# A change to a kernel

A Trainium2 kernel in Tile for eight cores. Each change is traced through the code before it is run; then its result is given, and at the end why.

## The inputs

From the reference program:

~~~python
D_MODEL = 1024
BATCH = 1
SEQ = 256
DEPTH = 2
NORM_EPS = 1e-6
D_FF = 2816
CONV_CH = 1024
CONV_WIDTH = 31
SSM_D_INNER = 1024
SSM_HEAD_DIM = 64
SSM_HEADS = SSM_D_INNER // SSM_HEAD_DIM
SSM_GROUPS = 2
SSM_STATE = 128
SSM_CONV_WIDTH = 4
SSM_CHUNK = 128
SSM_XBC = SSM_D_INNER + 2 * SSM_GROUPS * SSM_STATE
HYB_IN_COLS = 2 * CONV_CH + SSM_D_INNER + SSM_XBC + SSM_HEADS
HYB_MIX_WIDTH = CONV_CH + SSM_D_INNER
ATTN_HEAD_DIM = 64
ATTN_HEADS = 8
DILATED_PATTERNS = ((128, 1), (512, 4), (2048, 16))
ATTN_GROUPS = len(DILATED_PATTERNS)
ATTN_BLOCK = 128
ATTN_QKV_COLS = 3 * ATTN_GROUPS * ATTN_HEADS * ATTN_HEAD_DIM
ATTN_OUT_WIDTH = ATTN_HEADS * ATTN_HEAD_DIM
N_EVEN = (DEPTH + 1) // 2
N_ODD = DEPTH // 2
kernel_name = 'hybrid_conv_ssd_dilated_attn_macaron'
_drawn_inputs = setup_float32
def setup_float32(seed: int = 0) -> dict:
    key = jax.random.key(0)
    ks = jax.random.split(key, 20)
    def normal(k, shape, scale):
        return jax.random.normal(k, shape, jnp.float32) * scale
    x = normal(ks[0], (BATCH, SEQ, D_MODEL), 1.0)
    norm_g = 1.0 + normal(ks[1], (DEPTH, 6, D_MODEL), 0.05)
    ffn_w1 = normal(ks[2], (DEPTH, 2, D_MODEL, 2 * D_FF), D_MODEL ** -0.5)
    ffn_w2 = normal(ks[3], (DEPTH, 2, D_FF, D_MODEL), D_FF ** -0.5)
    hyb_w_in = normal(ks[4], (N_EVEN, D_MODEL, HYB_IN_COLS), D_MODEL ** -0.5)
    conv_dw_w = normal(ks[5], (N_EVEN, CONV_WIDTH, CONV_CH), CONV_WIDTH ** -0.5)
    conv_dw_b = normal(ks[6], (N_EVEN, CONV_CH), 0.02)
    conv_ln_g = 1.0 + normal(ks[7], (N_EVEN, CONV_CH), 0.05)
    conv_ln_b = normal(ks[8], (N_EVEN, CONV_CH), 0.02)
    ssm_conv_w = normal(ks[9], (N_EVEN, SSM_CONV_WIDTH, SSM_XBC), SSM_CONV_WIDTH ** -0.5)
    ssm_conv_b = normal(ks[10], (N_EVEN, SSM_XBC), 0.02)
    dt0 = jnp.exp(jax.random.uniform(ks[11], (N_EVEN, SSM_HEADS), jnp.float32, math.log(1e-3), math.log(1e-1)))
    ssm_dt_bias = dt0 + jnp.log(-jnp.expm1(-dt0))
    ssm_a_log = jnp.log(jax.random.uniform(ks[12], (N_EVEN, SSM_HEADS), jnp.float32, 1.0, 16.0))
    ssm_d = 1.0 + normal(ks[13], (N_EVEN, SSM_HEADS), 0.1)
    ssm_norm_g = 1.0 + normal(ks[14], (N_EVEN, SSM_D_INNER), 0.05)
    hyb_w_out = normal(ks[15], (N_EVEN, HYB_MIX_WIDTH, D_MODEL), HYB_MIX_WIDTH ** -0.5)
    attn_w_qkv = normal(ks[16], (N_ODD, D_MODEL, ATTN_QKV_COLS), D_MODEL ** -0.5)
    attn_w_o = normal(ks[17], (N_ODD, ATTN_OUT_WIDTH, D_MODEL), ATTN_OUT_WIDTH ** -0.5)
    return {'x': x, 'norm_g': norm_g, 'ffn_w1': ffn_w1, 'ffn_w2': ffn_w2, 'hyb_w_in': hyb_w_in, 'conv_dw_w': conv_dw_w, 'conv_dw_b': conv_dw_b, 'conv_ln_g': conv_ln_g, 'conv_ln_b': conv_ln_b, 'ssm_conv_w': ssm_conv_w, 'ssm_conv_b': ssm_conv_b, 'ssm_dt_bias': ssm_dt_bias, 'ssm_a_log': ssm_a_log, 'ssm_d': ssm_d, 'ssm_norm_g': ssm_norm_g, 'hyb_w_out': hyb_w_out, 'attn_w_qkv': attn_w_qkv, 'attn_w_o': attn_w_o}
def setup_float32(seed=0):
    import zlib
    import numpy as np
    out = dict(_drawn_inputs(seed))
    spreads = {}
    factors = {'conv_ln_b': 5.765, 'ssm_conv_b': 2.676}
    for name, (base, spread) in spreads.items():
        noise = np.random.default_rng([zlib.crc32(name.encode()), seed]).standard_normal(out[name].shape)
        drawn = base * np.exp(spread * noise) if base else spread * noise
        out[name] = jnp.asarray(drawn.astype(out[name].dtype))
    for name, factor in factors.items():
        out[name] = (out[name] * factor).astype(out[name].dtype)
    return out
def setup_inputs():
    return {k: jnp.asarray(v).astype(jnp.bfloat16) for k, v in setup_float32(0).items()}
~~~

## The kernel

This version passes the check below. Parts that the changes do not touch are left out, as marked.

~~~python
import ml_dtypes
import numpy as np
import concourse.bass as bass
from concourse import mybir
BF = mybir.dt.bfloat16
F32 = mybir.dt.float32
I32 = mybir.dt.int32
ALU = mybir.AluOpType
AF = mybir.ActivationFunctionType
ADD, MUL, SUB, MAX, MIN = ALU.add, ALU.mult, ALU.subtract, ALU.max, ALU.min
NC = 8
EPS = 1e-6
D = 1024
FF = 352
MT = ((0, 128), (128, 128), (256, 96))
MM = 58
NEG = -30000.0
RS_K2 = 3.8930598920142656e37
RS_P = -3.3325839350971465
RS_Q = 4.988771757030694
RS_S = 2.3490202534985943e18
ALL = ("core_a", "core_b", "hbm")
def input_shard_spec():
    return {
        "ffn_w2": (None, None, ALL, None),
        "conv_dw_w": (None, None, ALL),
        "conv_dw_b": (None, ALL),
        "ssm_dt_bias": (None, ALL),
        "ssm_a_log": (None, ALL),
        "ssm_d": (None, ALL),
    }
# ... lines 32 to 34 left out
    ident = np.eye(128, dtype=np.float32).astype(bf)
# ... lines 36 to 46 left out
def kernel(tc, ins, outs):
# ... lines 48 to 50 left out
    d_um = nc.inline_tensor(um_np, name="c_um")
    d_bias = nc.inline_tensor(bias_np, name="c_bias")
    pid = nc.sync.partition_id()
    grp = pid // 4
    V, S, P, G = nc.vector, nc.scalar, nc.tensor, nc.gpsimd
# ... lines 56 to 60 left out
    ):
        def gate(dma, inst):
            if inst is not None:
                tc.add_manual_dep(
                    dma.ins, inst.ins.name,
                    mybir.DependencyInfo(mybir.DependencyClass.Sync, mybir.DependencyReason.DATA),
                    reason="load pacing",
                )
        bank_of = [0]
        def psg(shape, dt=F32):
            return pp.tile(shape, dt, name="g", tag=f"g{bank_of[0]}", bufs=4)
        bank_of = [0]
        def psg(shape, dt=F32):
            return pp.tile(shape, dt, name="g", tag=f"g{bank_of[0]}", bufs=4)
        w1, w2 = {}, {}
        clock = [0.0]
        dma_free = [0.0]
        load_q = []
        def load_now(o, i_, inst=None):
            gate(nc.sync.dma_start(out=o, in_=i_), inst)
        def pump(inst):
            while load_q and dma_free[0] <= clock[0]:
                o, i_, ns, k_ = load_q.pop(0)
                load_now(o, i_, inst)
                dma_free[0] = max(dma_free[0], clock[0] - 500) + ns * (1.0 if k_ == "w_in" else 1.2)
        def need(*tiles):
            last = max([k for k, q in enumerate(load_q) if q[3] in tiles], default=-1)
            for _ in range(last + 1):
                o, i_, ns, _ = load_q.pop(0)
                load_now(o, i_)
                dma_free[0] = max(dma_free[0], clock[0]) + ns
        def w1_chunks(l, i):
            wg = cp.tile([128, 8, FF], BF, name=f"w1g{l}{i}", tag="w1g", bufs=2)
            wu = cp.tile([128, 8, FF], BF, name=f"w1u{l}{i}", tag="w1u", bufs=2)
            w1[l, i] = (wg, wu)
            out = []
            for w, off in ((wg, 0), (wu, 2816)):
                for q in range(2):
                    src = ins["ffn_w1"][l, i // 2, q * 512:(q + 1) * 512, bass.ds(pid * FF + off, FF)]
                    out.append((w[:, q * 4:(q + 1) * 4, :], src.rearrange("(k p) n -> p k n", p=128), 1060, f"w1{'u' if off else 'g'}{l}{i}"))
            return out
        def w2_chunks(l, i):
            w = cp.tile([128, 3, D], BF, name=f"w2{l}{i}", tag="w2", bufs=2)
            w2[l, i] = w
            return [(w[0:n, k, :], ins["ffn_w2"][l, i // 2, o:o + n, :], 750, f"w2{l}{i}") for k, (o, n) in enumerate(MT)]
        x = ins["x"]
        ident = cp.tile([128, 128], BF, name="ident")
        xt = [tp.tile([128, D], BF, name=f"xt{h}", tag="B2", bufs=3) for h in range(2)]
        grow = cp.tile([120, 128], BF, name="grow")
        xo = cp.tile([32, D], BF, name="xo")
        prow = cp.tile([47, 128], BF, name="prow")
        um = cp.tile([128, 256], F32, name="um")
        hp = cp.tile([2, 2], BF, name="hp")
        dsk = cp.tile([128, 1], BF, name="dsk")
# ... lines 115 to 121 left out
        load_now(*ch[2][:2])
        load_now(*ch[3][:2])
        w_in = cp.tile([128, 8, 6, 128], BF, name="w_in")
        w_dt = cp.tile([128, 8, 2], BF, name="w_dt")
        def col(off, n):
            return ins["hyb_w_in"][0, :, bass.ds(off, n)].rearrange("(k p) n -> p k n", p=128)
        xbc_off = (pid * 128, grp * 128 + 1024, grp * 128 + 1280)
        for c_ in w2_chunks(0, 0):
            load_now(*c_[:2])
        for h in range(2):
            nc.sync.dma_start(out=xo[16 * h:16 * h + 16, :], in_=x[0, bass.ds(pid * 16 + 128 * h, 16), :])
        load_now(w_in[:, :, 3, :], col(pid * 128 + 1024, 128))
        nc.sync.dma_start(out=prow[0:31, :], in_=ins["conv_dw_w"][0])
        nc.sync.dma_start(out=prow[31:32, :], in_=ins["conv_dw_b"][:, :])
        for j, off in enumerate(xbc_off):
            nc.sync.dma_start(out=prow[32 + 4 * j:36 + 4 * j, :], in_=ins["ssm_conv_w"][0, :, bass.ds(off, 128)])
            nc.sync.dma_start(out=prow[44 + j:45 + j, :], in_=ins["ssm_conv_b"][:, bass.ds(off, 128)])
        r0 = 96
        for nm in ("conv_ln_g", "conv_ln_b", "ssm_norm_g"):
            nc.sync.dma_start(out=grow[r0:r0 + 8, :], in_=ins[nm][0].rearrange("(c p) -> c p", p=128))
            r0 += 8
        nc.sync.dma_start(out=w_dt[:], in_=col(pid * 2 + 4608, 2))
        nc.sync.dma_start(out=um[:], in_=d_um[:, :])
        nc.sync.dma_start(out=hp[:, 0:1], in_=ins["ssm_dt_bias"].rearrange("o h -> h o"))
        nc.sync.dma_start(out=hp[:, 1:2], in_=ins["ssm_a_log"].rearrange("o h -> h o"))
        for h in range(2):
            nc.sync.dma_start(out=dsk[64 * h:64 * h + 64, :], in_=ins["ssm_d"][0:1, h:h + 1].to_broadcast([64, 1]))
        for j, off in ((4, pid * 128), (0, xbc_off[0] + 3072), (1, xbc_off[1] + 3072), (2, xbc_off[2] + 3072), (5, pid * 128 + 2048)):
            load_q.append((w_in[:, :, j, :], col(off, 128), 1450, "w_in"))
        S.preload_act_table_set("silu_and_others")
        ones_mean = cp.tile([128, 128], BF, name="ones_mean")
        V.memset(ones_mean[:], 1.0 / D)
        eps_row = cp.tile([1, 128], F32, name="eps_row")
        V.memset(eps_row[:], EPS)
        one_row = cp.tile([1, 128], F32, name="one_row")
        V.memset(one_row[:], 1.0)
        vbuf = cp.tile([128, 30 + 256], BF, name="vbuf")
        V.memset(vbuf[:, 0:30], 0.0)
        xbuf = cp.tile([128, 3, 3 + 256], BF, name="xbuf")
        V.memset(xbuf[:, :, 0:3], 0.0)
        xact = cp.tile([128, 3, 256], BF, name="xact")
        state = cp.tile([128, 128], BF, name="state")
        q0p = cp.tile([128, 2, 2, 128], BF, name="q0p")
        V.memset(q0p[:].rearrange("p a b c -> p (a b c)"), 0.0)
        q2t = cp.tile([64, 256], BF, name="q2t")
        k01 = cp.tile([128, 256], BF, name="k01")
        k2t = cp.tile([64, 256], BF, name="k2t")
        vtok = cp.tile([128, 2, 192], BF, name="vtok")
        def rsqrt(ps, n, out):
            tg = (lambda s: dict(tag="F", bufs=9)) if n == 128 else (lambda s: dict(tag=s, bufs=3))
            u = tp.tile([128, n], F32, name="rq_u", **tg("rq_u"))
            V.tensor_scalar(u[:].bitcast(I32), ps.bitcast(I32), 1, 0x3FFFFFFF, op0=ALU.logical_shift_right, op1=ALU.bitwise_xor)
            a = tp.tile([128, n], F32, name="rq_a", **tg("rq_a"))
            V.scalar_tensor_tensor(a[:], u[:], RS_K2, u[:], op0=MUL, op1=MUL)
            us = tp.tile([128, n], F32, name="rq_s", **tg("rq_s"))
            V.tensor_scalar(us[:], u[:], RS_S, None, op0=MUL)
            b = tp.tile([128, n], F32, name="rq_b", **tg("rq_b"))
            V.tensor_tensor(b[:], a[:], ps, op=MUL)
            c = tp.tile([128, n], F32, name="rq_c", **tg("rq_c"))
            V.scalar_tensor_tensor(c[:], b[:], RS_P, b[:], op0=ADD, op1=MUL)
            V.scalar_tensor_tensor(out, c[:], RS_Q, us[:], op0=ADD, op1=MUL)
        def mean_sq(st, sq_of, eps_rhs):
            P.matmul(st, lhsT=eps_row[:], rhs=eps_rhs, start=True, stop=False)
            for c in range(8):
                P.matmul(st, lhsT=ones_mean[:], rhs=sq_of(c), start=False, stop=(c == 7))
        def bc_tok(ap8, n=16):
            return ap8.unsqueeze(2).to_broadcast([128, 8, n])
        def bc_c(ap16):
            return ap16.unsqueeze(1).to_broadcast([128, 8, 16])
        def tailbank():
            return psg([128, 160])
        warm = cp.tile([128, 128], BF, name="warm")
        V.memset(warm[:], 0.0)
        wps = psg([128, 128])
        for _ in range(36):
            P.matmul(wps[:], lhsT=warm[:], rhs=warm[:], start=True, stop=True)
        gps = psg([128, 120], BF)
        P.transpose(gps[:, 0:96], grow[0:96, :], ident[0:96, 0:96])
        gT = cp.tile([128, 96], F32, name="gT")
        V.tensor_copy(gT[:], gps[:, 0:96])
        idf = cp.tile([128, 128], F32, name="idf")
        V.tensor_copy(idf[:], ident[:])
        rhs_of, r2_of, hres, ss, hg_of = [None] * 2, [None] * 2, [None] * 2, [None] * 2, [None] * 2
        r2_at = [0.0, 0.0]
        def gain(l, i, half=False):
            k = (l * 6 + i) * 8
            return (gH if half else gT)[:, k:k + 8]
        pairs = {(0, 0): ((0, 1, True), (0, 2)), (0, 1): ((0, 3), (0, 4)), (0, 2): ((0, 5, True), (1, 0)),
                 (1, 0): ((1, 1, True), (1, 2)), (1, 1): ((1, 3), (1, 4)), (1, 2): ((1, 5, True), None)}
        gidx = {k: j for j, k in enumerate(pairs)}
        gH = cp.tile([128, 96], F32, name="gH")
        gP = cp.tile([128, 5, 8], F32, name="gP")
        ss0 = cp.tile([1, 32], F32, name="ss0")
        h0 = [cp.tile([128, 8, 16], F32, name=f"h0{H}") for H in range(2)]
        def first_norm(H):
            junk = tp.tile([128, D], BF, name="junk", tag="B2", bufs=3)
            ssq = tp.tile([128, 1], F32, name="ssq")
            S.activation(junk[:], xt[H][:], AF.Square, accum_out=ssq[:])
            xp = psg([128, 8, 128], BF)
            u0 = cp.tile([128, 8, 128], BF, name=f"u0{H}")
            for c in range(8):
                P.transpose(xp[:, c, :], xt[H][:, c * 128:(c + 1) * 128], ident[:])
            for q in range(2):
                V.tensor_tensor(u0[:, 4 * q:4 * q + 4, :], xp[:, 4 * q:4 * q + 4, :], gT[:, 4 * q:4 * q + 4].unsqueeze(2).to_broadcast([128, 4, 128]), op=MUL)
            rhs_of[H] = lambda c, u0=u0: u0[:, c, :]
            yield 500, 1600
            ms = tp.tile([128, 1], F32, name="ms")
            V.tensor_scalar(ms[:], ssq[:], 1.0 / D, EPS, op0=MUL, op1=ADD)
            rt = tp.tile([128, 1], F32, name="rt")
            rsqrt(ms[:], 1, rt[:])
            rb_ = tp.tile([128, 128], F32, name="rtb", tag="F", bufs=9)
            V.tensor_copy(rb_[:], rt[:].to_broadcast([128, 128]))
            yield 0, 1200
            pr = psg([128, 128])
            P.matmul(pr[:], lhsT=rb_[:], rhs=idf[:], start=True, stop=True)
            r2 = cp.tile([128, 128], F32, name=f"r20{H}")
            V.tensor_copy(r2[:], pr[:])
            r2_of[H] = r2[:]
            yield 250, 0
        def own_tokens():
            V.tensor_scalar(gH[:], gT[:], 0.5, None, op0=MUL)
            for j, (a_, b_) in enumerate(pairs.values()):
                if b_ is not None:
                    V.tensor_tensor(gP[:, j, :], gain(*a_), gain(*b_), op=MUL)
            xop = psg([128, 8, 32], BF)
            for c in range(8):
                P.transpose(xop[:, c, :], xo[:, c * 128:(c + 1) * 128], ident[0:32, 0:32])
            sqo = tp.tile([128, 8, 32], BF, name="sqo", tag="B2", bufs=3)
            S.activation(sqo[:], xop[:], AF.Square)
            for H in range(2):
                V.tensor_copy(h0[H][:], xop[:, :, 16 * H:16 * H + 16])
                hres[H] = h0[H]
                hg = tp.tile([128, 8, 16], F32, name="hg", bufs=4)
                G.tensor_tensor(hg[:], h0[H][:], bc_tok(gain(0, 2)), op=MUL)
                hg_of[H] = hg
            yield 250, 500
            sto = psg([128, 32])
            mean_sq(sto[:], lambda c: sqo[:, c, :], one_row[:, 0:32])
            V.tensor_copy(ss0[:], sto[0:1, :])
            for H in range(2):
                ss[H] = ss0[:, 16 * H:16 * H + 16]
            yield 250, 0
        lnT = cp.tile([128, 24], F32, name="lnT")
        pT = cp.tile([128, 47], F32, name="pT")
        hpf = cp.tile([2, 2], F32, name="hpf")
        id2 = cp.tile([2, 2], F32, name="id2")
        negA = cp.tile([2, 1], F32, name="negA")
        dskf = cp.tile([128, 1], F32, name="dskf")
        diag = cp.tile([128, 43, 128], BF, name="diag")
        def params():
            yield from own_tokens()
            yield 0, 3000
            gps2 = psg([128, 24], BF)
            P.transpose(gps2[:], grow[96:120, :], ident[96:120, 96:120])
            V.tensor_copy(lnT[:], gps2[:])
            pps = psg([128, 47], BF)
            P.transpose(pps[:], prow[:], ident[0:47, 0:47])
            V.tensor_copy(pT[:], pps[:])
            V.tensor_copy(hpf[:], hp[:])
            V.tensor_copy(id2[:], ident[0:2, 0:2])
            V.tensor_copy(dskf[:], dsk[:])
            yield 100, 400
            for k in range(43):
                kk = k if k < 31 else k + 1
                if k % 3:
                    V.tensor_scalar(diag[:, k, :], ident[:], pT[:, kk:kk + 1], None, op0=MUL)
                else:
                    S.activation(diag[:, k, :], ident[:], AF.Copy, scale=pT[:, kk:kk + 1])
                    yield 0, 420
# ... lines 291 to 305 left out
        for key, shp, dt in names:
            bufs[key] = cp.tile(shp, dt, name="x_" + "_".join(map(str, key)))
# ... lines 308 to 310 left out
        ) as cc:
            for (key, _, _), sem in zip(names, cc.sems):
                sem_of[key] = sem
            def a2a(key, src):
                dst = bufs[key]
                inc = cc.remote_dma_broadcast_einops(dst[:], src, remote_sem=sem_of[key], rearrange="R p S c -> S p R c")
                cc.wait_inc(sem_of[key], inc, acquire=[dst[:]])
                return dst
            def ag(key, src, pat="R p c -> S p R c"):
                dst = bufs[key]
                inc = cc.remote_dma_broadcast_einops(dst[:], src, remote_sem=sem_of[key], repeat=pat)
                cc.wait_inc(sem_of[key], inc, acquire=[dst[:]])
                return dst
            def f16(name, dt=F32, bufs_=3):
                if dt == F32 and bufs_ == 3:
                    return tp.tile([128, 8, 16], dt, name=name, tag="H", bufs=8)
                return tp.tile([128, 8, 16], dt, name=name, bufs=bufs_)
            def tail(H, y, tb, key, eps_rhs):
                a_, b_ = pairs[key]
                g1 = gain(*a_)
                h = hres[H]
                sq = f16("sqy", BF)
                S.activation(sq[:], y, AF.Square)
                if b_ is not None:
                    yg2 = f16("yg2")
                    V.tensor_tensor(yg2[:], y, bc_tok(gP[:, gidx[key], :]), op=MUL)
                yield 0, 350
                st = tb[:, 128:144]
                mean_sq(st, lambda c: sq[:, c, :], eps_rhs)
                yield 300, 100
                v = tp.tile([128, 16], F32, name="v", bufs=3)
                rsqrt(st, 16, v[:])
                yield 0, 700
                if b_ is not None:
                    t2 = f16("t2")
                    V.tensor_tensor(t2[:], yg2[:], bc_c(v[:]), op=MUL)
                    us = f16("us", BF)
                    V.tensor_tensor(us[:], t2[:], hg_of[H][:], op=ADD)
                    agu = ag(("ag",) + key + (H,), us[:].rearrange("p c t -> p (c t)"))
                    yield 0, 500
                t_ag = clock[0]
                yg = f16("yg")
                V.tensor_tensor(yg[:], y, bc_tok(g1), op=MUL)
                t1 = f16("t1")
                V.tensor_tensor(t1[:], yg[:], bc_c(v[:]), op=MUL)
                hn = f16("hn" if b_ is not None else "hnb", F32 if b_ is not None else BF, 4)
                V.tensor_tensor(hn[:], h[:], t1[:], op=ADD)
                hres[H] = hn
                if b_ is None:
                    yield 0, 700
                    return
                yield 0, 700
                sq2 = f16("sqh", BF)
                S.activation(sq2[:], hn[:], AF.Square)
                yield 0, 300
                st2 = tb[:, 144:160]
                mean_sq(st2, lambda c: sq2[:, c, :], one_row[:, 0:16])
                yield 300, 100
                r2 = tp.tile([128, 16], F32, name="r2s", bufs=3)
                rsqrt(st2, 16, r2[:])
                agr = ag(("r2",) + key + (H,), r2[:])
                if key[1] != 0:
                    s_ = tp.tile([1, 16], F32, name="ssr", bufs=4)
                    V.tensor_copy(s_[:], st2[0:1, :])
                    ss[H] = s_[:]
                nxt = {(0, 0): (0, 1), (0, 1): (0, 2), (0, 2): (1, 0), (1, 0): (1, 1), (1, 1): (1, 2)}[key]
                if pairs[nxt][1] is not None:
                    hg = f16("hg", F32, 4)
                    G.tensor_tensor(hg[:], hn[:], bc_tok(gain(*pairs[nxt][1])), op=MUL)
                    hg_of[H] = hg
                rhs_of[H] = lambda c, agu=agu: agu[:, :, c * 16:(c + 1) * 16]
                r2_of[H] = agr[:].rearrange("p r t -> p (r t)")
                r2_at[H] = clock[0] + 700 + 1200
                yield 0, max(0, t_ag + 1450 - clock[0]), True
            def ffn(l, i, H):
                wg, wu = w1[l, i]
                w2t = w2[l, i]
                need(f"w1g{l}{i}", f"w1u{l}{i}", f"w2{l}{i}")
                rhs, r2 = rhs_of[H], r2_of[H]
                pg = psg([128, 3, 128])
                pu = psg([128, 3, 128])
                hT = tp.tile([128, 3, 128], BF, name="hT", bufs=2)
                gr = tp.tile([128, 3, 128], F32, name="gr", tag="F3", bufs=3)
                sl = tp.tile([128, 3, 128], F32, name="sl", tag="F3", bufs=3)
                parts = ((128, 0, 2), (96, 2, 3))
                def w1mm(ps, w, m):
                    o, n = MT[m]
                    for c in range(8):
                        mm = P.matmul(ps[0:n, m, :], lhsT=w[:, c, o:o + n], rhs=rhs(c), start=(c == 0), stop=(c == 7))
                        if c == 0:
                            pump(mm)
                    return 8 * MM, 0
                def gate_part(n, a, b):
                    rb = r2[0:n].unsqueeze(1).to_broadcast([n, b - a, 128])
                    V.tensor_tensor(gr[0:n, a:b, :], pg[0:n, a:b, :], rb, op=MUL)
                    S.activation(sl[0:n, a:b, :], gr[0:n, a:b, :], AF.Silu)
                def up_part(n, a, b):
                    V.tensor_tensor(hT[0:n, a:b, :], sl[0:n, a:b, :], pu[0:n, a:b, :], op=MUL)
                yield w1mm(pg, wg, 0)
                yield w1mm(pg, wg, 1)
                yield w1mm(pg, wg, 2)
                yield w1mm(pu, wu, 0)
                if clock[0] < r2_at[H]:
                    yield w1mm(pu, wu, 1)
                    gate_part(*parts[0])
# ... lines 416 to 419 left out
                    yield 0, 500
                else:
                    gate_part(*parts[0])
                    gate_part(*parts[1])
# ... lines 424 to 428 left out
                def w2mm(j, k):
                    o, n = MT[k]
                    for ct in range(4):
                        cc0 = (j * 4 + ct) * 128
                        P.matmul(py[j][:, ct, :], lhsT=w2t[0:n, k, cc0:cc0 + 128], rhs=hT[0:n, k, :],
                                 start=(k == 0 and ct == 0), stop=(k == 2), skip_group_check=True)
# ... lines 435 to 438 left out
                src = tp.tile([128, 8, 8, 16], BF, name="ysrc", tag="B2", bufs=3)
                def evac(eng, j, a, b):
                    o_ = src[:, :, j * 4 + a:j * 4 + b, :].rearrange("p s c t -> p c s t")
                    i_ = py[j][:, a:b, :].rearrange("p c (s t) -> p c s t", s=8)
                    if eng is S:
                        S.activation(o_, i_, AF.Copy)
                    else:
                        V.tensor_copy(o_, i_)
# ... lines 447 to 449 left out
                evac(V, 1, 0, 4)
                rs = a2a(("rs", l, i, H), src[:].rearrange("p s c t -> p s (c t)"))
                yield 8 * MM, 700 + 1450
                tb = tailbank()
                for r in range(8):
                    mm = P.matmul(tb[:, 0:128], lhsT=ident[:], rhs=rs[:, r, :], start=(r == 0), stop=(r == 7))
                    if r == 0:
                        pump(mm)
                yield 8 * MM, 100
                yield from tail(H, tb[:, 0:128].rearrange("p (c t) -> p c t", c=8), tb, (l, i), ss[H])
            def projg(ps, rhs, lhs):
                for c in range(8):
                    mm = P.matmul(ps, lhsT=lhs(c), rhs=rhs(c), start=(c == 0), stop=(c == 7))
                    if c == 0:
                        pump(mm)
                return 8 * MM, 0
            def hyb_in(H):
                need("w_in", "w_out0", "w_out1")
                rhs, r2 = rhs_of[H], r2_of[H]
                c0 = H * 128
                def rb(n):
                    return r2.unsqueeze(1).to_broadcast([128, n, 128])
                pa = psg([128, 3, 128])
                pb = psg([128, 3, 128])
                yield projg(pa[:, 0, :], rhs, lambda c: w_in[:, c, 3, :])
                yield projg(pa[:, 1, :], rhs, lambda c: w_in[:, c, 4, :])
                for j in range(3):
                    yield projg(pb[:, j, :], rhs, lambda c: w_in[:, c, j, :])
                gr = tp.tile([128, 2, 128], F32, name="gvr", tag="K", bufs=4)
                V.tensor_tensor(gr[:], pa[:, 0:2, :], rb(2), op=MUL)
                th = tp.tile([128, 128], F32, name="th", tag="F", bufs=9)
                S.activation(th[:], gr[:, 0, :], AF.Tanh, scale=0.5)
                V.tensor_tensor(xbuf[:, :, 3 + c0:3 + c0 + 128], pb[:], rb(3), op=MUL)
                hv = tp.tile([128, 128], F32, name="hv", tag="F", bufs=9)
# ... lines 484 to 488 left out
                zr = tp.tile([128, 128], F32, name="zr", tag="F", bufs=9)
                V.tensor_tensor(zr[:], pz[:, 0, :], r2, op=MUL)
                zs = tp.tile([128, 128], F32, name="zs")
                S.activation(zs[:], zr[:], AF.Silu)
                dtr = tp.tile([2, 128], F32, name="dtr", tag="F", bufs=9)
                V.tensor_tensor(dtr[:], pz[0:2, 1, :], r2[0:2], op=MUL)
                V.tensor_scalar(dtr[:], dtr[:], hpf[:, 0:1], None, op0=ADD)
                nab = tp.tile([2, 128], F32, name="nab", tag="F", bufs=9)
                V.scalar_tensor_tensor(nab[:], dtr[:], -1.0, dtr[:], op0=MUL, op1=MIN)
                pc4 = psg([128, 3, 128])
                for j in range(3):
                    for k in range(4):
                        P.matmul(pc4[:, j, :], lhsT=diag[:, 31 + 4 * j + k, :], rhs=xbuf[:, j, c0 + k:c0 + k + 128], start=(k == 0), stop=(k == 3))
                    S.activation(xact[:, j, c0:c0 + 128], pc4[:, j, :], AF.Silu, bias=pT[:, 44 + j:45 + j])
                yield 12 * MM, 0
                pc = psg([128, 128])
                for k in range(16):
                    P.matmul(pc[:], lhsT=diag[:, k, :], rhs=vbuf[:, c0 + k:c0 + k + 128], start=(k == 0), stop=False)
                yield 16 * MM, 0
                S.preload_act_table_set("natural_log_exp_and_others")
                if H == 0:
                    S.activation(negA[:], hpf[:, 1:2], AF.Exp)
                    V.tensor_scalar(negA[:], negA[:], -1.0, None, op0=MUL)
                en = tp.tile([2, 128], F32, name="en", tag="F", bufs=9)
                S.activation(en[:], nab[:], AF.Exp)
                ln = tp.tile([2, 128], F32, name="ln", tag="F", bufs=9)
                S.activation(ln[:], en[:], AF.Ln, bias=1.0)
                dtT = tp.tile([2, 128], F32, name="dtT", tag="F", bufs=9)
                V.scalar_tensor_tensor(dtT[:], dtr[:], 0.0, ln[:], op0=MAX, op1=ADD)
                avT = tp.tile([2, 128], F32, name="avT", tag="F", bufs=9)
                V.tensor_scalar(avT[:], dtT[:], negA[:], None, op0=MUL)
                for k in range(16, 31):
                    P.matmul(pc[:], lhsT=diag[:, k, :], rhs=vbuf[:, c0 + k:c0 + k + 128], start=False, stop=(k == 30))
                hs = tp.tile([128, 8, 16], BF, name="hs")
                V.tensor_scalar(hs[:].rearrange("p s t -> p (s t)"), pc[:], pT[:, 31:32], None, op0=ADD)
                hid = a2a(("hid", H), hs[:])
                yield 15 * MM, 0
                xT, bT, cT = (xact[:, j, c0:c0 + 128] for j in range(3))
                nk = 2 if H == 0 else 1
                ptx = psg([128, 2, 128], BF)
                P.transpose(ptx[:, 0, :], xT, ident[:])
                if H == 0:
                    P.transpose(ptx[:, 1, :], bT, ident[:])
                xk = tp.tile([128, 2, 128], BF, name="xk")
                V.tensor_copy(xk[:, 0:nk, :], ptx[:, 0:nk, :])
# ... lines 534 to 539 left out
                dta = tp.tile([128, 4], F32, name="dta")
                V.tensor_copy(dta[:], pda[:, 0, 0:4])
                dt, av = dta[:, 0:2], dta[:, 2:4]
                abc = tp.tile([128, 2, 128], F32, name="abc", tag="K", bufs=4)
# ... lines 544 to 546 left out
                nac = tp.tile([128, 2], F32, name="nac")
# ... lines 548 to 551 left out
                dm = tp.tile([128, 2, 128], F32, name="dm", tag="K", bufs=4)
                V.tensor_tensor(dm[:], pab, um[:, 128:256].unsqueeze(1).to_broadcast([128, 2, 128]), op=ADD)
                ee = tp.tile([128, 2, 128], F32, name="ee", tag="K", bufs=4)
                for h in range(2):
                    S.activation(ee[:, h, :], dm[:, h, :], AF.Exp, bias=nac[:, h:h + 1])
                if H == 0:
                    wst = tp.tile([128, 2], F32, name="wst")
# ... lines 559 to 561 left out
                else:
                    eb = tp.tile([128, 2, 128], F32, name="eb", tag="K", bufs=4)
# ... lines 564 to 566 left out
                mm_ = tp.tile([128, 2, 128], BF, name="mmat")
                for h in range(2):
                    V.scalar_tensor_tensor(mm_[:, h, :], pcb[:], dt[:, h:h + 1], ee[:, h, :], op0=MUL, op1=MUL)
                if H == 1:
                    cs = tp.tile([128, 2, 128], BF, name="cs")
                    V.tensor_tensor(cs[:], eb[:], cT.unsqueeze(1).to_broadcast([128, 2, 128]), op=MUL)
                yield 0, 600
                py = psg([128, 128])
                for h in range(2):
                    o_ = py[64 * h:64 * h + 64, :]
                    P.matmul(o_, lhsT=xk[:, 0, 64 * h:64 * h + 64], rhs=mm_[:, h, :], start=True, stop=(H == 0))
                    if H == 1:
                        P.matmul(o_, lhsT=state[:, 64 * h:64 * h + 64], rhs=cs[:, h, :], start=False, stop=True)
                yd = tp.tile([128, 128], F32, name="yd", tag="F", bufs=9)
                V.scalar_tensor_tensor(yd[:], xT, dskf[:], py[:], op0=MUL, op1=ADD)
                ys = tp.tile([128, 8, 16], BF, name="ys")
# ... lines 583 to 586 left out
                if H == 0:
                    xw = tp.tile([128, 2, 64], BF, name="xw")
                    V.tensor_tensor(xw[:], xk[:, 0, :].rearrange("p (h d) -> p h d", h=2), wst[:].unsqueeze(2).to_broadcast([128, 2, 64]), op=MUL)
                    pst = psg([128, 128])
                    P.matmul(pst[:], lhsT=xk[:, 1, :], rhs=xw[:].rearrange("p h d -> p (h d)"), start=True, stop=True)
                    V.tensor_copy(state[:], pst[:])
                    yield 60, 0
                tb = tailbank()
                pmu = tb[:, 128:144]
                for r in range(8):
                    P.matmul(pmu, lhsT=ones_mean[:], rhs=hid[:, r, :], start=(r == 0), stop=(r == 7))
                xc = f16("xc")
                V.tensor_tensor(xc[:], hid[:], bc_c(pmu), op=SUB)
# ... lines 600 to 607 left out
                v = tp.tile([128, 16], F32, name="v", bufs=3)
# ... lines 609 to 616 left out
                yield 0, 900
                pmt = psg([128, 2, 8, 16])
                pm = [pmt[:, b_] for b_ in range(2)]
                def wo(b, act, c_from, c_to):
                    for ct in range(c_from, c_to):
                        for r in range(8):
                            mm = P.matmul(pm[b][:, ct, :], lhsT=w_out[b][:, r, ct * 128:ct * 128 + 128], rhs=act[:, r, :], start=(r == 0), stop=(r == 7))
                            if r == 0:
                                pump(mm)
                    return (c_to - c_from) * 200, 0
                for q in range(4):
                    yield wo(0, ya, 2 * q, 2 * q + 2)
# ... lines 629 to 635 left out
                for q in range(4):
                    yield wo(1, yb, 2 * q, 2 * q + 2)
                    if q == 0:
                        st2 = tb[:, 128:144]
                        mean_sq(st2, lambda c: sq2[:, c, :], one_row[:, 0:16])
                        v2 = tp.tile([128, 16], F32, name="v2")
# ... lines 642 to 648 left out
            def attn(H):
# ... lines 650 to 668 left out
                vT = tp.tile([128, 2, 128], BF, name="vT")
# ... lines 670 to 673 left out
                nm = tp.tile([128, 2], F32, name="nm")
# ... lines 675 to 683 left out
                if H == 1:
                    nmx = tp.tile([128, 1], F32, name="nmx")
# ... lines 686 to 693 left out
                pr, sm = [], tp.tile([128, 2], F32, name="sm")
                for n_, ps in enumerate(sc):
                    p_ = tp.tile([128, 384], BF, name="prob", bufs=3)
# ... lines 697 to 700 left out
                rc = tp.tile([128, 1], F32, name="rc")
                if H == 1:
                    sm2 = tp.tile([128, 1], F32, name="sm2")
# ... lines 704 to 709 left out
                for n_ in range(nb):
                    pn = tp.tile([128, 384], BF, name="pn")
# ... lines 712 to 716 left out
                    pT_ = tp.tile([128, 3, 128], BF, name="probT")
# ... lines 718 to 728 left out
                os_ = tp.tile([64, 8, 16], BF, name="os")
# ... lines 730 to 734 left out
                for q in range(4):
                    for ct in (2 * q, 2 * q + 1):
                        for r in range(8):
                            mm = P.matmul(pm[:, ct, :], lhsT=w_o[:, r, ct * 128:ct * 128 + 128], rhs=at[:, r, :], start=(r == 0), stop=(r == 7))
                            if r == 0:
                                pump(mm)
                    yield 400, 0
                yield from tail(H, pm, tb, (1, 1), one_row[:, 0:16])
            def finish(H):
                hn = hres[H]
                po = psg([16, D], BF)
                for c in range(8):
                    P.transpose(po[:, c * 128:(c + 1) * 128], hn[:, c, :], ident[:])
                ob = tp.tile([16, D], BF, name="ob", tag="B2", bufs=3)
                V.tensor_copy(ob[:, 0:512], po[:, 0:512])
                S.activation(ob[:, 512:1024], po[:, 512:1024], AF.Copy)
                fin = ag(("out", H), ob[:], "R p c -> S (R p) c")
                nc.sync.dma_start(out=outs[0][0, H * 128:H * 128 + 128, :], in_=fin[:])
                yield 500, 0
            w_out = [cp.tile([128, 8, D], BF, name=f"w_out{b}", tag=f"wo{b}") for b in range(2)]
# ... lines 755 to 757 left out
            def prepare(stage):
                if stage in late:
                    return
                late[stage] = True
                if stage == "m0":
                    load_q.extend(w1_chunks(0, 2) + w2_chunks(0, 2))
                elif stage == "f1":
                    load_q.extend(w1_chunks(1, 0) + w2_chunks(1, 0))
                elif stage == "f2":
                    late["w_qkv"] = cp.tile([128, 8, 576], BF, name="w_qkv", tag="wo0")
                    late["abias"] = cp.tile([128, 768], BF, name="abias")
                    late["w_o"] = cp.tile([64, 8, D], BF, name="w_o", tag="wo1")
                    for k in range(8):
                        load_q.append((
                            late["w_qkv"][:, k, :].rearrange("p (c d) -> p c d", d=64),
                            ins["attn_w_qkv"][0, k * 128:(k + 1) * 128, :].rearrange("p (c h d) -> p c h d", h=8, d=64)[:, :, bass.ds(pid, 1), :].squeeze(2),
                            820, "w_qkv",
                        ))
                    load_q.append((late["abias"][:], d_bias[bass.ds(pid, 1), :, :].squeeze(0), 600, "abias"))
                    wos = ins["attn_w_o"][0].rearrange("(r p) n -> p r n", p=64)
                    for r in range(4):
                        load_q.append((late["w_o"][:, 2 * r:2 * r + 2, :], wos[:, 2 * r:2 * r + 2, :], 800, "w_o"))
                elif stage == "m1":
                    load_q.extend(w1_chunks(1, 2) + w2_chunks(1, 2))
            def stream(H):
                yield from first_norm(H)
                yield from ffn(0, 0, H)
                prepare("m0")
                if H == 1:
                    prepare("f1")
                yield from hyb_in(H)
                if H == 1:
                    prepare("f2")
                yield from ffn(0, 2, H)
                if H == 1:
                    prepare("m1")
                yield from ffn(1, 0, H)
                yield from attn(H)
                yield from ffn(1, 2, H)
                yield from finish(H)
            ET = mybir.EngineType
            with tc.manual_schedule(engines={ET.PE, ET.Activation, ET.DVE, ET.Pool, ET.SP}):
                live = [[0.0, 0, stream(0), False], [2000.0, 1, stream(1), False], [4500.0, 2, params(), False]]
                last = 0
                pe_free = 0.0
                while live:
                    live.sort(key=lambda s: (s[0], s[1]))
                    ready = [s for s in live if s[0] <= pe_free]
                    cur = min(ready, key=lambda s: (s[3], s[1] != last if s[3] else s[0])) if ready else live[0]
                    clock[0] = max(cur[0], pe_free if cur[1] < 2 else 0.0)
                    bank_of[0] = min(cur[1], 1)
                    try:
                        pe, lat, *bulk = next(cur[2])
                    except StopIteration:
                        live.remove(cur)
                        continue
                    if pe:
                        pe_free = clock[0] + pe
                    cur[0] = clock[0] + pe + lat
                    cur[3] = bool(bulk) or (lat == 0 and pe >= 390)
                    last = cur[1] if cur[1] < 2 else last
~~~

## The check

Each version is built for the chip and then run in the instruction-level simulator with its race detector on. The run must end, and the outputs must be finite and agree with the reference within bounds. A version can fail by a data race, a semaphore race, a deadlock, NaN or inf, wrong values, a read of memory that it has not written, or a refusal by the build. The simulator fills memory that was never written with NaN and refuses most reads of bytes that still belong to an earlier tile. Tile gives a tile its slot at its first write; tiles of one tag take their slots in the order in which the code first writes them, while other ready work may be reordered; a deadlock over slots is found when the kernel is built. The race detector takes semaphore waits and drains, with what follows from them, as order. Queue order serves between TensorE's matmuls and transposes, except in the row-tile case below; on another engine it does not order a compute instruction's write after an earlier compute instruction's read, whatever the distance. It also counts as data races, when nothing orders them, two engines on one PSUM bank and 32-partition quadrant, reads included; two matmuls from different row tiles of one tiling mode into one bank and quadrant; and two Pool instructions in which different Q7 cores both read or both write the same 16 partitions, the cores being counted from each operand's start partition. A wait on an engine's compute instruction covers its earlier compute instructions. Most reads of SBUF or PSUM bytes last written under another tensor's name are refused, padding included.

## Change 1, to the kernel above

~~~diff
--- before.py
+++ after.py
@@ -74,7 +74,7 @@
             return pp.tile(shape, dt, name="g", tag=f"g{bank_of[0]}", bufs=4)
         w1, w2 = {}, {}
         clock = [0.0]
-        dma_free = [0.0]
+        dma_free = [6500.0]
         load_q = []
         def load_now(o, i_, inst=None):
             gate(nc.sync.dma_start(out=o, in_=i_), inst)
@@ -130,24 +130,27 @@
             load_now(*c_[:2])
         for h in range(2):
             nc.sync.dma_start(out=xo[16 * h:16 * h + 16, :], in_=x[0, bass.ds(pid * 16 + 128 * h, 16), :])
-        load_now(w_in[:, :, 3, :], col(pid * 128 + 1024, 128))
-        nc.sync.dma_start(out=prow[0:31, :], in_=ins["conv_dw_w"][0])
-        nc.sync.dma_start(out=prow[31:32, :], in_=ins["conv_dw_b"][:, :])
+        smalls = [(prow[0:31, :], ins["conv_dw_w"][0]), (prow[31:32, :], ins["conv_dw_b"][:, :])]
         for j, off in enumerate(xbc_off):
-            nc.sync.dma_start(out=prow[32 + 4 * j:36 + 4 * j, :], in_=ins["ssm_conv_w"][0, :, bass.ds(off, 128)])
-            nc.sync.dma_start(out=prow[44 + j:45 + j, :], in_=ins["ssm_conv_b"][:, bass.ds(off, 128)])
+            smalls.append((prow[32 + 4 * j:36 + 4 * j, :], ins["ssm_conv_w"][0, :, bass.ds(off, 128)]))
+            smalls.append((prow[44 + j:45 + j, :], ins["ssm_conv_b"][:, bass.ds(off, 128)]))
         r0 = 96
         for nm in ("conv_ln_g", "conv_ln_b", "ssm_norm_g"):
-            nc.sync.dma_start(out=grow[r0:r0 + 8, :], in_=ins[nm][0].rearrange("(c p) -> c p", p=128))
+            smalls.append((grow[r0:r0 + 8, :], ins[nm][0].rearrange("(c p) -> c p", p=128)))
             r0 += 8
-        nc.sync.dma_start(out=w_dt[:], in_=col(pid * 2 + 4608, 2))
-        nc.sync.dma_start(out=um[:], in_=d_um[:, :])
-        nc.sync.dma_start(out=hp[:, 0:1], in_=ins["ssm_dt_bias"].rearrange("o h -> h o"))
-        nc.sync.dma_start(out=hp[:, 1:2], in_=ins["ssm_a_log"].rearrange("o h -> h o"))
+        smalls.append((w_dt[:], col(pid * 2 + 4608, 2)))
+        smalls.append((um[:], d_um[:, :]))
+        smalls.append((hp[:, 0:1], ins["ssm_dt_bias"].rearrange("o h -> h o")))
+        smalls.append((hp[:, 1:2], ins["ssm_a_log"].rearrange("o h -> h o")))
         for h in range(2):
-            nc.sync.dma_start(out=dsk[64 * h:64 * h + 64, :], in_=ins["ssm_d"][0:1, h:h + 1].to_broadcast([64, 1]))
-        for j, off in ((4, pid * 128), (0, xbc_off[0] + 3072), (1, xbc_off[1] + 3072), (2, xbc_off[2] + 3072), (5, pid * 128 + 2048)):
-            load_q.append((w_in[:, :, j, :], col(off, 128), 1450, "w_in"))
+            smalls.append((dsk[64 * h:64 * h + 64, :], ins["ssm_d"][0:1, h:h + 1].to_broadcast([64, 1])))
+        for j, off in ((3, pid * 128 + 1024), (4, pid * 128), (0, xbc_off[0] + 3072), (1, xbc_off[1] + 3072), (2, xbc_off[2] + 3072), (5, pid * 128 + 2048)):
+            for q in range(2):
+                src = ins["hyb_w_in"][0, 512 * q:512 * q + 512, bass.ds(off, 128)].rearrange("(k p) n -> p k n", p=128)
+                load_q.append((w_in[:, 4 * q:4 * q + 4, j, :], src, 730, "w_in"))
+                for o_, i_ in smalls[:2]:
+                    load_q.append((o_, i_, 0, "w_in"))
+                smalls = smalls[2:]
         S.preload_act_table_set("silu_and_others")
         ones_mean = cp.tile([128, 128], BF, name="ones_mean")
         V.memset(ones_mean[:], 1.0 / D)
@@ -193,7 +196,7 @@
         warm = cp.tile([128, 128], BF, name="warm")
         V.memset(warm[:], 0.0)
         wps = psg([128, 128])
-        for _ in range(36):
+        for _ in range(13):
             P.matmul(wps[:], lhsT=warm[:], rhs=warm[:], start=True, stop=True)
         gps = psg([128, 120], BF)
         P.transpose(gps[:, 0:96], grow[0:96, :], ident[0:96, 0:96])
@@ -217,27 +220,31 @@
             junk = tp.tile([128, D], BF, name="junk", tag="B2", bufs=3)
             ssq = tp.tile([128, 1], F32, name="ssq")
             S.activation(junk[:], xt[H][:], AF.Square, accum_out=ssq[:])
-            xp = psg([128, 8, 128], BF)
             u0 = cp.tile([128, 8, 128], BF, name=f"u0{H}")
-            for c in range(8):
-                P.transpose(xp[:, c, :], xt[H][:, c * 128:(c + 1) * 128], ident[:])
             for q in range(2):
-                V.tensor_tensor(u0[:, 4 * q:4 * q + 4, :], xp[:, 4 * q:4 * q + 4, :], gT[:, 4 * q:4 * q + 4].unsqueeze(2).to_broadcast([128, 4, 128]), op=MUL)
+                xp = psg([128, 4, 128], BF)
+                for c in range(4):
+                    P.transpose(xp[:, c, :], xt[H][:, (4 * q + c) * 128:(4 * q + c + 1) * 128], ident[:])
+                if q == 0:
+                    V.tensor_tensor(u0[:, 0:4, :], xp[:], gT[:, 0:4].unsqueeze(2).to_broadcast([128, 4, 128]), op=MUL)
+                else:
+                    for c in range(4):
+                        S.activation(u0[:, 4 + c, :], xp[:, c, :], AF.Copy, scale=gT[:, 4 + c:5 + c])
             rhs_of[H] = lambda c, u0=u0: u0[:, c, :]
-            yield 500, 1600
             ms = tp.tile([128, 1], F32, name="ms")
             V.tensor_scalar(ms[:], ssq[:], 1.0 / D, EPS, op0=MUL, op1=ADD)
             rt = tp.tile([128, 1], F32, name="rt")
             rsqrt(ms[:], 1, rt[:])
             rb_ = tp.tile([128, 128], F32, name="rtb", tag="F", bufs=9)
             V.tensor_copy(rb_[:], rt[:].to_broadcast([128, 128]))
-            yield 0, 1200
+            first_r[H] = rb_
+        first_r = [None, None]
+        def first_scale(H):
             pr = psg([128, 128])
-            P.matmul(pr[:], lhsT=rb_[:], rhs=idf[:], start=True, stop=True)
+            P.matmul(pr[:], lhsT=first_r[H][:], rhs=idf[:], start=True, stop=True)
             r2 = cp.tile([128, 128], F32, name=f"r20{H}")
             V.tensor_copy(r2[:], pr[:])
             r2_of[H] = r2[:]
-            yield 250, 0
         def own_tokens():
             V.tensor_scalar(gH[:], gT[:], 0.5, None, op0=MUL)
             for j, (a_, b_) in enumerate(pairs.values()):
@@ -386,7 +393,7 @@
                 wg, wu = w1[l, i]
                 w2t = w2[l, i]
                 need(f"w1g{l}{i}", f"w1u{l}{i}", f"w2{l}{i}")
-                rhs, r2 = rhs_of[H], r2_of[H]
+                rhs = rhs_of[H]
                 pg = psg([128, 3, 128])
                 pu = psg([128, 3, 128])
                 hT = tp.tile([128, 3, 128], BF, name="hT", bufs=2)
@@ -409,6 +416,9 @@
                 yield w1mm(pg, wg, 0)
                 yield w1mm(pg, wg, 1)
                 yield w1mm(pg, wg, 2)
+                if (l, i) == (0, 0):
+                    first_scale(H)
+                r2 = r2_of[H]
                 yield w1mm(pu, wu, 0)
                 if clock[0] < r2_at[H]:
                     yield w1mm(pu, wu, 1)
@@ -780,7 +790,8 @@
                 elif stage == "m1":
                     load_q.extend(w1_chunks(1, 2) + w2_chunks(1, 2))
             def stream(H):
-                yield from first_norm(H)
+                first_norm(H)
+                yield 500, 900, True
                 yield from ffn(0, 0, H)
                 prepare("m0")
                 if H == 1:
@@ -797,7 +808,7 @@
                 yield from finish(H)
             ET = mybir.EngineType
             with tc.manual_schedule(engines={ET.PE, ET.Activation, ET.DVE, ET.Pool, ET.SP}):
-                live = [[0.0, 0, stream(0), False], [2000.0, 1, stream(1), False], [4500.0, 2, params(), False]]
+                live = [[0.0, 0, stream(0), False], [2000.0, 1, stream(1), False], [5000.0, 2, params(), False]]
                 last = 0
                 pe_free = 0.0
                 while live:
~~~

### Trace

1. Hunks in order.
   - `dma_free` starts at 6500.0 instead of 0.0: timing of `pump`.
   - Loads of `w_in[:, :, 3, :]`, `prow`, `grow[96:120]`, `w_dt`, `um`, `hp`, `dsk` leave the immediate SP stream and enter `load_q` between twelve half chunks of `w_in`.
   - Warm-up matmuls go from 36 to 13, on `wps`.
   - `first_norm` uses two `[128, 4, 128]` BF PSUM tiles per half, with ScalarE evacuating the second. It is no longer a generator, and `first_r` carries `rb_` (tag F).
   - `first_scale` is new: a `[128,128]` F32 PSUM tile and `r20{H}`, called in `ffn(0,0)`. The read of `r2_of[H]` moves after it.
   - `stream` calls `first_norm(H)` and yields `500, 900, True`.
   - `params()` starts at 5000.0 instead of 4500.0.

2. Length of `smalls`. There are 2 from `conv_dw`, 6 from the `xbc_off` loop, 3 for `grow`, 4 (`w_dt`, `um`, two `hp`) and 2 `dsk`, so 17. The queue loop has 6 x 2 = 12 trips taking two each, so room for 24. None is dropped. Indices 0,1 follow chunk 1; 2,3 follow chunk 2; 4,5 chunk 3; 6,7 chunk 4; 8,9 (two of the `grow` rows) chunk 5; 10 (the third `grow` rows) and 11 (`w_dt`) chunk 6; 12,13 (`um`, `hp[:,0:1]`) chunk 7; 14,15 (`hp[:,1:2]`, first `dsk`) chunk 8; 16 (second `dsk`) chunk 9. The `w_in` halves cover k 0..3 and 4..7 for j = 3,4,0,1,2,5, the same elements as before.

3. When does the queue release them? `while load_q and dma_free[0] <= clock[0]` pops the head, and a `w_in` chunk adds 730 x 1.0. A small adds 0, yet is popped only under the same test. From 6500, chunk n needs a clock of at least 6500 + 730(n-1), and smalls behind chunk n need at least 6500 + 730n. The term `max(dma_free[0], clock[0] - 500)` can only delay this. So:
   - `prow` indices 6,7: clock >= 9420.
   - `grow` indices 8,9: clock >= 10150.
   - `grow` index 10: clock >= 10880.
   - `hp`: clock >= 11610 and 12340.
   - `dsk`: clock >= 12340 and 13070.
   The only other exit is `need(...)` naming `w_in`, which is in `hyb_in`.

4. Who reads these outside `hyb_in`? `params()` has `P.transpose(gps2[:], grow[96:120, :], ident[96:120, 96:120])`, then `P.transpose(pps[:], prow[:], ...)`, `V.tensor_copy(hpf[:], hp[:])` and `V.tensor_copy(dskf[:], dsk[:])`. It contains no `need`. Question: at what model clock are these lines traced?

5. The clock of `params`. For stream 2, `clock[0] = max(cur[0], 0.0)`, so only its own time counts. First trip at 5000: `own_tokens` yields `250, 500`, giving 5750. Second trip at 5750 yields `250, 0`, giving 6000. Third trip at 6000 yields `0, 3000`, giving 9000. Fourth trip at 9000 traces the four reads. The left-out lines of `ffn` do not enter this chain.

6. Could a `pump` with clock 10880 come before that fourth trip? Take the first trips by hand. At 0, stream 0 runs `first_norm` (pe_free 500, next 1400). At 1400 and 1864 it runs `w1mm(pg, wg, 0)` and `(.., 1)`. At 2328 stream 1 is ready and not bulk, so `first_norm(1)` runs (pe_free 2828). At 2828 stream 0 runs part 2; at 3292 it runs `first_scale(0)` and `w1mm(pu, wu, 0)`. No pump pops, as 6500 is above each clock. Later, once `pe_free` reaches 9000, `params` is ready and its flag is False. The key prefers False, then the smallest time. Only a non-bulk stream with time below 9000 can go first, and after one step its time is at least the clock it ran at, hence 9000 or more. So at most one such step per stream, and the printed steps of that phase cost about 464 each. The clock stays near 9000 to 9950, below 10150. If nothing is ready, `live[0]` is the smallest time, again no later than 9000.

7. Could stream 0 reach `need("w_in", ...)` first? Using only printed delays: `w1mm(pu, wu, 0)` starts at 3292 and ends at 3756. Then the `8 * MM, 700 + 1450` yield gives at least 6370; the reduction 464 + 100 gives 6934; `tail` adds 350 (7284), 300 + 100 (7684), 700 (8384), 500 (8884), 700 (9584), then 300, 300 + 100, and so on. `hyb_in(0)` starts well beyond 10000, even with the left-out `ffn` steps counted as zero. Stream 1 is later still. So `need` does not rescue the reads.

8. Does another line write these bytes? The removed lines were the immediate writers of `grow[96:120]`, `prow`, `hp` and `dsk`. Lines 115 to 121 are left out and presumably hold the first loads (`grow[0:96]`, `ident`, `xt`). The previous code needed its own DMAs for rows 96 to 119, so those lines are not expected to cover them. At the fourth trip of `params`, `grow[96:120]` therefore has no earlier write. The framework derives dependencies from traced accesses, so a DMA traced later is ordered after the read, not before it. TensorE reads unwritten rows. `hp` and `dsk` have no write at all yet, and `prow[44:47]` is at best partly filled.

9. PSUM in `first_norm`. `[128, 4, 128]` BF is 1 KiB per partition, within one bank. Tag g0 with four buffers takes `wps`, `gps`, `xp`, `xp`, then `pg`, `pu`, `pr` recycle tiles whose readers are already traced. Does the rotation close a circle? `pr` takes the slot of `xp`, read by `V.tensor_tensor` before any consumer of `pr`, so no cycle forms. Each BF transpose writes 128 contiguous elements, an even count, which the Trainium skill's PSUM page allows.

10. ScalarE evacuation: `scale=gT[:, 4 + c:5 + c]` is a `[128,1]` F32 SBUF operand and the input is a BF PSUM read, both legal. `gT` is written by `V.tensor_copy(gT[:], gps[:, 0:96])` earlier. ScalarE on the second `xp` and VectorE on the first use different tiles, hence different banks.

11. `first_scale`: `first_r[H]` is set in `first_norm(H)`, which runs before `ffn`. `first_r` is bound before either generator runs. `idf` is written earlier. `r2 = r2_of[H]` is assigned before `gate_part` is called, so the closure finds it. Tag F holds two `rtb` tiles of nine slots until `first_scale`; no starvation appears. Fewer warm-up matmuls only alter timing.

12. Weighing. The arithmetic of steps 3, 5 and 6 is fixed by Python constants, so the order is the same on every schedule: `params` reads `grow[96:120]`, then `prow`, `hp` and `dsk`, while loads of each still sit in `load_q`. The first thing met should be a read of never-written memory at the `gps2` transpose or at the copies of `hp` and `dsk`. NaN spreading through `lnT`, `pT` and `hpf` would be the same fault seen later. The remaining places close.

Verdict before the run: it reads memory that it has not written, or goes out of bounds (chance of passing: 5 in 100).

### Result

The version produced NaN or inf.

~~~text
concourse.bass_interp.WorkerFailure: Worker process crashed during simulation: 1 (exit code 1), 2 (exit code 1), 3 (exit code 1), 5 (exit code 1), 6 (exit code 1), 7 (exit code 1), 8 (exit code 1)
Worker 1 raised bass_rust.NonfiniteError: g_507 has 3072 nan elements, 100%
(The other workers' errors are in this exception's `raised`, and on stderr.)
~~~

## Trying a fix

Steps 8 and 12 already found this: `g_507` has 3072 = 128 x 24 NaN elements, the shape of `gps2`, transposed from `grow[96:120]`. `params()` needs its own `need` on the queued small loads, which also serves `prow`, `hp` and `dsk` and leaves later `w_in` chunks paced.

~~~diff
--- before.py
+++ after.py
@@ -150,5 +150,5 @@
                 load_q.append((w_in[:, 4 * q:4 * q + 4, j, :], src, 730, "w_in"))
                 for o_, i_ in smalls[:2]:
-                    load_q.append((o_, i_, 0, "w_in"))
+                    load_q.append((o_, i_, 0, "small"))
                 smalls = smalls[2:]
         S.preload_act_table_set("silu_and_others")
@@ -279,4 +279,5 @@
             yield from own_tokens()
             yield 0, 3000
+            need("small")
             gps2 = psg([128, 24], BF)
             P.transpose(gps2[:], grow[96:120, :], ident[96:120, 96:120])
~~~

`need("small")` issues every entry through the second `dsk` load before the `gps2` transpose is traced, so all four parameter tiles have earlier writes. The last `w_in` chunk follows the smalls, so `hyb_in` still drains everything. The remaining risk is `diag`: its last slice is traced near clock 15380, while `hyb_in(0)` now starts earlier. A hand count puts `pc4` near 16000, but left-out `ffn` yields likely decide that margin. Chance of passing: 80 in 100.

The patched version read memory that it had not written, or went out of bounds.

~~~text
concourse.bass_interp.WorkerFailure: Worker process crashed during simulation: 1 (exit code 1), 2 (exit code 1), 3 (exit code 1), 4 (exit code 1), 5 (exit code 1), 6 (exit code 1), 7 (exit code 1), 8 (exit code 1)
Worker 1 raised RuntimeError: Attempt to read data for sbuf tensor state_144 (id: 26) accessed memory that's uninitialized
(The other workers' errors are in this exception's `raised`, and on stderr.)
~~~

### A second try, on top of the first

The NaN of the first message is gone; another fault that it hid now shows. Worker 1 reads `state` (`state_144`) uninitialised. Its only printed writer is `V.tensor_copy(state[:], pst[:])` in `hyb_in(0)`; its printed reader is the `H == 1` matmul into `py`. So stream 1 was likely traced past stream 0. The selection key allows it: among flagged steps `s[1] != last` keeps the last stream, so once stream 1 enters `hyb_in` after a tail step, its projections and convolutions can run while stream 0 waits at its own. Change 1's yields in `stream` shift both streams; the left-out yields hide the exact count. A repair must order the streams: holding stream 1 at the entry of `hyb_in` holds no working tiles, unlike a hold before `py`. `attn` likely shares the dependence through `k01` and `vtok`.

~~~diff
--- before.py
+++ after.py
@@ -535,4 +535,5 @@
                 hid = a2a(("hid", H), hs[:])
                 yield 15 * MM, 0
+                passed.add(("hyb", H))
                 xT, bT, cT = (xact[:, j, c0:c0 + 128] for j in range(3))
                 nk = 2 if H == 0 else 1
@@ -683,4 +684,5 @@
                 blocks = [(0, H)] if H == 0 else [(0, 1), (1, 0)]
                 sc = []
+                passed.add(("attn", H))
                 nm = tp.tile([128, 2], F32, name="nm")
                 for n_, (bi, kb) in enumerate(blocks):
@@ -791,4 +793,5 @@
                 elif stage == "m1":
                     load_q.extend(w1_chunks(1, 2) + w2_chunks(1, 2))
+            passed = set()
             def stream(H):
                 first_norm(H)
@@ -798,4 +801,6 @@
                 if H == 1:
                     prepare("f1")
+                while H == 1 and ("hyb", 0) not in passed:
+                    yield 0, 200
                 yield from hyb_in(H)
                 if H == 1:
@@ -805,4 +810,6 @@
                     prepare("m1")
                 yield from ffn(1, 0, H)
+                while H == 1 and ("attn", 0) not in passed:
+                    yield 0, 200
                 yield from attn(H)
                 yield from ffn(1, 2, H)
~~~

Stream 1 now enters `hyb_in` only after stream 0 has traced its last convolution. From there to `state` stream 0 likely has only unflagged steps, which precede flagged ones, while stream 1 still owes over 5000 of matmul time. The polling step adds 200 and leaves stream 0 runnable, so it ends. New risks are a wider lag before `prepare("f2")` and changed slot order in shared tags; both rest on left-out lines. Chance of passing: 70 in 100.

The patched version passed the check.

The pass, not run on a chip, bears out the queue repair and fits the overtaking, a guess over left-out yields. The patch cures the faults but over-orders: stream 1's projections, which read nothing of stream 0, are held too, and no run tested the `attn` hold alone. The hold also does not tie the read of `state` to its write: `passed.add(("hyb", H))` runs before `V.tensor_copy(state[:], pst[:])`, so that order still rests on modelled times and left-out yields. "over 5000" rests partly on left-out lines: the printed matmuls give 4814. "holds no working tiles": stream 1 holds `hn` and `hg`. Another place: nothing makes `hyb_in` wait for `diag`.

## Why change 1 failed

A read gets an order only after writes that are traced earlier, since dependencies follow the traced order of accesses. The rule comes from step 8. Before the change the loads of `grow`, `prow`, `hp` and `dsk` were issued immediately, ahead of `params()`, so no modelled clock could put the reader first.

The second fault falls under the same rule between the two streams. The key `s[1] != last` picks a flagged step by which stream ran last, not by which stream produces what the other reads. No printed line tied `hyb_in(1)` to `hyb_in(0)`; only the modelled times kept them in order. Change 1 altered those times, and `need("small")` does not touch `clock`, so this fault was already in the failing version.

On a chip the harm is real (not run): the transpose would read leftover SBUF bytes, and `lnT` is never rebuilt. `hp` and `dsk` would be read too early in the same way.

The trace in hindsight. The forecast named the right fault, which the simulator reported as NaN and not as a refused read. Steps 3, 5 and 6 decided it. Recounted: `hyb_in(0)` starts no earlier than 10334, since the last yield of `tail` holds it until `t_ag + 1450`.

One statement in step 9 is false: `pr` does not take the slot of `xp`. A tile gets its slot at its first write, and `first_scale` writes `pr` before `w1mm(pu, wu, 0)` first writes `pu`. In writing order `pg` follows `wps`, `pr` follows `gps` and `pu` follows the first `xp`. The readers of those tiles are traced earlier, so the conclusion that no circle forms still stands.

The end of step 12, "The remaining places close", is false too: the second run met `state` unwritten, and the trace had not compared the two streams inside `hyb_in`.

The first result settles step 8's doubt whether left-out lines fill rows 96 to 119: they do not fill them all. Step 6 rested partly on left-out `ffn` lines, and step 8 on a presumption about the early loads.

To carry over. When immediate loads move into a queue that a modelled clock releases, compute the release clock of each load and the clock of each reader. Check that every reader outside the queue's `need` calls is traced later. When a change shifts the modelled times of two streams, check also that each value one stream hands to the other is still written first.
